# A change to a kernel

A Trainium2 kernel in raw Bass for eight cores. Each change is traced through the code before it is run; then its result is given, and at the end why.

## The inputs

From the reference program:

~~~python
D_MODEL = 1024
BATCH = 16
SEQ = 2048
DEPTH = 1
DEC_BATCH = 16
DEC_SEQ = 64
PAST_LEN = 4096
CHUNK = 64
N_MEM = 256
H_A = 8
DH_A = 64
BAND_CHUNKS = 8
WIN_A = BAND_CHUNKS * CHUNK
REL_CLIP = 128
H_B = 4
DH_B = 64
H_M = 4
DH_M = 128
D_A = H_A * DH_A
D_B = H_B * 2 * DH_B
D_M = H_M * DH_M
N_BRANCH = 3
D_IN = 3 * D_A + 3 * D_B + D_M + N_BRANCH * D_MODEL
D_FF = 2816
CONV_W = 3
Q_BLOCK = 128
EPS = 1e-6
NEG_INF = -1e30
def setup_inputs(seed: int = 0) -> dict:
    key = jax.random.key(seed)
    ks = iter(jax.random.split(key, 40))
    def nrm(shape, scale=1.0):
        return jax.random.normal(next(ks), shape, jnp.float32) * scale
    a_buf = min(WIN_A, PAST_LEN)
    return {
        "x_prompt": nrm((BATCH, SEQ, D_MODEL)),
        "x_sample": nrm((DEC_BATCH, DEC_SEQ, D_MODEL)),
        "mem_prompt": nrm((BATCH, N_MEM, D_MODEL)),
        "cache_a_k": nrm((DEPTH, DEC_BATCH, a_buf, H_A, DH_A)),
        "cache_a_v": nrm((DEPTH, DEC_BATCH, a_buf, H_A, DH_A)),
        "cache_b_k": nrm((DEPTH, DEC_BATCH, PAST_LEN, H_B, 2 * DH_B)),
        "cache_b_v": nrm((DEPTH, DEC_BATCH, PAST_LEN, H_B, 2 * DH_B)),
        "cache_mem_k": nrm((DEPTH, DEC_BATCH, N_MEM, H_M, DH_M)),
        "cache_mem_v": nrm((DEPTH, DEC_BATCH, N_MEM, H_M, DH_M)),
        "state_ffn_conv": nrm((DEPTH, DEC_BATCH, CONV_W - 1, D_FF)),
        "g_mix": 1.0 + nrm((DEPTH, D_MODEL), 0.02),
        "w_in": nrm((DEPTH, D_MODEL, D_IN), D_MODEL ** -0.5),
        "b_gate": nrm((DEPTH, N_BRANCH * D_MODEL), 0.02),
        "rel_bias": nrm((DEPTH, H_A, 2 * REL_CLIP + 1), 0.1),
        "lam_q": nrm((DEPTH, 2, DH_B), 0.1),
        "lam_k": nrm((DEPTH, 2, DH_B), 0.1),
        "g_sub": 1.0 + nrm((DEPTH, 2 * DH_B), 0.02),
        "g_mem": 1.0 + nrm((DEPTH, D_MODEL), 0.02),
        "w_mem_kv": nrm((DEPTH, D_MODEL, 2 * D_M), D_MODEL ** -0.5),
        "w_oa": nrm((DEPTH, D_A, D_MODEL), D_A ** -0.5),
        "w_ob": nrm((DEPTH, D_B, D_MODEL), D_B ** -0.5),
        "w_om": nrm((DEPTH, D_M, D_MODEL), D_M ** -0.5),
        "w_out": nrm((DEPTH, D_MODEL, D_MODEL), D_MODEL ** -0.5),
        "g_ffn": 1.0 + nrm((DEPTH, D_MODEL), 0.02),
        "w_up": nrm((DEPTH, D_MODEL, 2 * D_FF), D_MODEL ** -0.5),
        "w_conv": nrm((DEPTH, CONV_W, D_FF), CONV_W ** -0.5),
        "b_conv": nrm((DEPTH, D_FF), 0.02),
        "w_down": nrm((DEPTH, D_FF, D_MODEL), D_FF ** -0.5),
        "g_final": 1.0 + nrm((D_MODEL,), 0.02),
    }
~~~

## The kernel

This version passes the check below. Parts that the changes do not touch are left out, as marked.

~~~python
# ... lines 1 to 3 stand in the diff
import concourse.mybir as mybir
from concourse.bass_utils import run_bass_kernel_spmd
F32 = mybir.dt.float32
BF16 = mybir.dt.bfloat16
AF = mybir.ActivationFunctionType
ALU = mybir.AluOpType
AX = mybir.AxisListType
D = 1024
KD = 8
SEQ = 2048
TS = 512
NSTEP = SEQ // TS
DFF = 2816
NFF = 22
LPAST = 4096
EPS = 1e-6
LAM_INIT = 0.2
# ... lines 21 to 27 stand in the diff
class Signal:
    def __init__(self, handle):
        self.handle = handle
        self.count = 0
class Values:
# ... lines 33 to 43 left out
    def up(self, name, *events):
        s = self.sema(name)
        s.count += 1
        for ev in events:
            self.events[ev] = (name, s.count)
        return s.handle, 1
    def up_dma(self, name, *events):
        s = self.sema(name)
        s.count += 16
        for ev in events:
            self.events[ev] = (name, s.count)
        return s.handle, 16
    def also(self, name, event):
        self.events[event] = (name, self.sema(name).count)
    def has(self, *event):
        return self.known is not None and event in self.known.events
    def number(self, kind, key):
        of = self.numbers.setdefault(kind, {})
        of[key] = len(of)
        return of[key]
    def count(self, kind):
        return len(self.numbers.get(kind, {}))
    def of(self, kind, key):
        return self.numbers[kind][key]
# ... lines 68 to 72 left out
    def wait_ge(self, *event):
        if self.values.known is None:
            return
        name, value = self.values.known.events[event]
        if self.passed.get(name, 0) < value:
            self.passed[name] = value
            self.e.wait_ge(self.values.sema(name).handle, value)
# ... lines 80 to 88 left out
def program(nc, es, v):
    pe, act, dve, pool, sp = [Engine(e, v) for e in (nc.tensor, nc.scalar, nc.vector, nc.gpsimd, nc.sync)]
    def din(name, shape):
        return nc.dram_tensor(name, list(shape), F32, kind="ExternalInput").ap()
    def dout(name, shape):
        return nc.dram_tensor(name, list(shape), F32, kind="ExternalOutput").ap()
# ... lines 95 to 130 left out
    hT = sb("hT", [128, KD, TS], BF16)
# ... lines 132 to 141 left out
    stg = sb("stg", [128, 3, 512], F32)
# ... lines 143 to 147 left out
    psall = es.enter_context(nc.psum_tensor("ps", [128, 8, 512], F32))
    ps = [psall[:, i, :] for i in range(8)]
# ... lines 150 to 153 left out
    SAMPLE = 8
    prompt = lambda n: n < SAMPLE
    ntok = lambda n: TS if prompt(n) else 128
    tiles = lambda n: [(i * 128, 128) for i in range(4)] if prompt(n) else [(0, 64), (64, 64)]
    last_t = lambda n: prompt(n) and n % 4 == 3
# ... lines 159 to 169 left out
    load_no = {key: w for w, key in enumerate(loads)}
# ... lines 171 to 177 left out
    def wview(n, key, c0, K, ncol):
        return ring[:, load_no[(n, key)] % NRING, c0:c0 + K * ncol].rearrange("p (k c) -> p k c", k=K)
# ... lines 180 to 193 left out
    def cast_slot(e, by, w):
        idx = w
        if w >= len(SLOT_KEYS):
            return
        for x, (ix, c0, c1) in enumerate(pieces):
            if ix != idx or cast_by_act(c0) != (by == "a"):
                continue
            e.wait_ge("landed", x)
            if w >= NRING:
                e.wait_ge("slot", w - NRING)
                e.wait_ge("kept", w - NRING)
            dst = ring[:, w % NRING, c0:c1].rearrange("p (a c) -> p a c", c=512)
            if by == "a":
                act.e.activation(out=dst, in_=home(x, c1 - c0), func=AF.Copy).then_inc(*v.up("a_cast", ("cast", x), ("cast_a", idx)))
            else:
                dve.e.tensor_copy(out=dst, in_=home(x, c1 - c0)).then_inc(*v.up("d_cast", ("cast", x), ("cast_d", idx)))
    def s_pieces(idx):
        for x, (ix, c0, c1) in enumerate(pieces):
            if ix == idx:
                if x >= NHOME:
                    sp.wait_ge("cast", x - NHOME)
                sp.e.dma_start(out=home(x, c1 - c0), in_=wslots[idx, :, c0:c1].rearrange("p (a c) -> p a c", c=512)
                               ).then_inc(*v.up_dma("landed%d" % (x % NHOME), ("landed", x)))
    def s_keep(idx):
        c = slot_cols(SLOT_KEYS[idx])
        for by in ("cast_a", "cast_d"):
            sp.wait_ge(by, idx)
        sp.e.dma_start(out=wscr[idx, :, 0:c], in_=ring[:, idx % NRING, 0:c]).then_inc(*v.up_dma("kept%d" % (idx % NRING), ("kept", idx)))
    def begin(key):
        g = v.number("gemm", key)
        if g >= 7:
            pe.wait_ge("free", g - 7)
        return ps[g % 7]
    def all_free():
        g = v.count("gemm")
        for j in range(max(0, g - 7), g):
            pe.wait_ge("free", j)
# ... lines 231 to 237 left out
        kind, n, i = key[0], key[1], key[2]
# ... lines 239 to 243 left out
    def pool_copies(key):
        return staged(key) and key[0] in ("tva", "tvb", "tmv")
    def t_norm(kind, n, i, tsz):
# ... lines 247 to 249 left out
        if w:
            pe.wait_ge("bank7", w - 1)
# ... lines 252 to 262 left out
    def s_ahead(n, i):
        k = ahead_no[(n, i)]
        if k >= 3:
            pn, pi = ahead[k - 3]
            sp.wait_ge("xn", norm_no[("mix", pn, pi)])
        for f in (6, 7):
            sp.wait_ge("m", n - 1, f)
        if k % 3:
            sp.wait_ge("ffn", n - 1, NFF - 1)
        c0, tsz = tiles(n)[i]
        src = xp[n // 4, (n % 4) * TS + c0:(n % 4) * TS + c0 + tsz, :] if prompt(n) else xs[i, :, :]
        sp.e.dma_start(out=x_rows("mix", n, i)[0:tsz, :], in_=src).then_inc(*v.up_dma("ahead%d" % (k % 3), ("xin", "mix", n, i)))
# ... lines 275 to 277 left out
        if kind in ("mix", "mem"):
# ... lines 279 to 291 left out
    def a_hT(kind, n, i, c0, tsz):
        u = norm_no[(kind, n, i)]
        if by_act(i):
            act.wait_ge("tr", u)
            act.e.activation(out=hT[:, :, c0:c0 + tsz], in_=psT.rearrange("p (k c) -> p k c", k=KD)[:, :, 0:tsz],
                             func=AF.Copy).then_inc(*v.up("a_hT", ("hT", u), ("bank7", v.of("bank7", ("norm", u)))))
# ... lines 298 to 306 left out
    def d_hT(kind, n, i, c0, tsz):
        u = norm_no[(kind, n, i)]
        if not by_act(i):
            dve.wait_ge("tr", u)
            dve.e.tensor_copy(out=hT[:, :, c0:c0 + tsz], in_=psT.rearrange("p (k c) -> p k c", k=KD)[:, :, 0:tsz]
                              ).then_inc(*v.up("d_hT", ("hT", u), ("bank7", v.of("bank7", ("norm", u)))))
    def t_wait_hT(kind, n):
        for i in range(4 if kind == "mem" else len(tiles(n))):
            pe.wait_ge("hT", norm_no[(kind, n, i)])
    def a_stage(key, bk, tsz, ncol, dst):
        s = v.of("stg", key)
        if by_act(key[2]):
            act.wait_ge("full", key)
            if s >= 3:
                act.wait_ge("stored", s - 3)
                if v.has("vcopy", s - 3):
                    act.wait_ge("vcopy", s - 3)
            act.e.activation(out=stg[0:tsz, s % 3, 0:ncol], in_=bk[0:tsz, 0:ncol], func=AF.Copy
                             ).then_inc(*v.up("a_stg", ("stg", s), ("ev", key), freed(key)))
        act.wait_ge("stg", s)
        act.e.dma_start(out=dst, in_=stg[0:tsz, s % 3, 0:ncol]).then_inc(*v.up_dma("stored%d" % (s % 3), ("stored", s)))
    def d_stage(key, bk, tsz, ncol):
        s = v.of("stg", key)
        if not by_act(key[2]):
            dve.wait_ge("full", key)
            if s >= 3:
                dve.wait_ge("stored", s - 3)
                if v.has("vcopy", s - 3):
                    dve.wait_ge("vcopy", s - 3)
            dve.e.tensor_copy(out=stg[0:tsz, s % 3, 0:ncol], in_=bk[0:tsz, 0:ncol]
                              ).then_inc(*v.up("d_stg", ("stg", s), ("ev", key), freed(key)))
    def p_copy(key, dst, tsz):
        s = v.of("stg", key)
        pool.wait_ge("stg", s)
        pool.e.tensor_copy(out=dst, in_=stg[0:tsz, s % 3, :].rearrange("p (h d) -> p h d", h=dst.shape[1])).then_inc(*v.up("p_vcopy", ("vcopy", s), ("vrow", key)))
    def t_fm(key, wv, c0, K, rhs, ncols, kpart=128):
# ... lines 343 to 346 left out
    def t_tm(key, lhs, tsz, wv, ncol, K, waits=None):
        bk = begin(key)
        for k in range(K):
            if waits is not None:
# ... lines 351 to 353 left out
    def t_slot(n, key):
        w = load_no[(n, key)]
        if w < len(SLOT_KEYS):
            pe.wait_ge("cast_a", w)
            pe.wait_ge("cast_d", w)
        else:
            pe.wait_ge("ring", w)
    def t_slot_done(n, key):
        v.also("pe_gemm", ("slot", load_no[(n, key)]))
    def t_mem():
# ... lines 364 to 367 left out
        wv = wview(("mem", 0), ("mem", 0), 0, KD, 512)
# ... lines 369 to 375 left out
        wv = wview(("mem", 0), ("mem", 1), 0, KD, 512)
# ... lines 377 to 380 left out
    def a_mem():
# ... lines 382 to 385 left out
        for c in (0, 2):
            act.wait_ge("full", ("mk", 0, c))
            act.e.activation(out=mkT[:, c, :], in_=bank(("mk", 0, c))[:, :], func=AF.Copy
                             ).then_inc(*v.up("a_ev", ("ev", ("mk", 0, c)), freed(("mk", 0, c))))
        for kind, out in (("tmk", pm_k), ("tmv", pm_v)):
# ... lines 391 to 394 left out
    def d_mem():
# ... lines 396 to 398 left out
        cast_slot(dve, "d", 2)
        for c in (1, 3):
            dve.wait_ge("full", ("mk", 0, c))
            dve.e.tensor_copy(out=mkT[:, c, :], in_=bank(("mk", 0, c))[:, :]
                              ).then_inc(*v.up("d_ev", ("ev", ("mk", 0, c)), freed(("mk", 0, c))))
        for kind in ("tmk", "tmv"):
            if kind == "tmv":
                cast_slot(dve, "d", 3)
            for i in range(4):
                d_stage((kind, 0, i), bank((kind, 0, i)), 128, 512)
    def p_mem():
        for i in range(4):
            pool.e.dma_start(out=xt[:, i, :], in_=memp[i // 2, (i % 2) * 128:(i % 2 + 1) * 128, :]
                             ).then_inc(*v.up_dma("xin%d" % i, ("xin", "mem", 0, i)))
        pool.wait_ge("xn", norm_no[("mem", 0, 3)])
        pool.e.dma_start(out=gb[:, 2, :], in_=g4[3, :, :]).then_inc(*v.up_dma("gain2", ("gain", "fin", 0)))
# ... lines 415 to 418 left out
    def p_load_x(n, i):
        c0, tsz = tiles(n)[i]
        src = xp[n // 4, (n % 4) * TS + c0:(n % 4) * TS + c0 + tsz, :] if prompt(n) else xs[i, :, :]
# ... lines 422 to 425 left out
        pool.e.dma_start(out=xt[0:tsz, i, :], in_=src).then_inc(*v.up_dma("xin%d" % i, ("xres", n, i), *([("xin", "mix", 0, i)] if n == 0 else [])))
    def fm_dst(kind, n, c):
        if kind == "ka":
            return kaT[:, c, (n % 2) * TS:(n % 2) * TS + TS] if prompt(n) else kaT[:, c, 0:128]
        if kind == "kb":
            return kbT[:, c, (n % 4) * TS:(n % 4 + 1) * TS] if prompt(n) else kbT[:, c, 0:128]
        return U[:, {"qa": 0, "qb": 4, "qm": 8}[kind] + c, 0:ntok(n)]
    def tm_dram(kind, n, i):
        if not prompt(n):
            return {"tka": sa_k, "tva": sa_v}[kind][i, 448:512, :] if kind in ("tka", "tva") else {"tkb": sb_k, "tvb": sb_v}[kind][i, :, :]
        b, r = n // 4, (n % 4) * TS + i * 128
        if kind in ("tka", "tva"):
            return {"tka": pa_k, "tva": pa_v}[kind][b, i * 128:(i + 1) * 128, :]
# ... lines 439 to 445 stand in the diff
        return out
    def t_proj(n):
        t_wait_hT("mix", n)
        for kind, g, fm, tm in proj_parts(n):
            t_slot(n, ("in", g))
            wv = wview(n, ("in", g), 0, KD, 512)
            if fm:
                for c in range(4):
                    t_fm((kind, n, c), wv, c * 128, KD, lambda k: hT[:, k, 0:ntok(n)], ntok(n))
            if tm:
                for i, (c0, tsz) in enumerate(tiles(n)):
                    key = ("t" + kind, n, i)
                    if staged(key):
                        v.number("stg", key)
                    t_tm(key, lambda k: hT[:, k, c0:c0 + tsz], tsz, wv, 512, KD)
            t_slot_done(n, ("in", g))
    def a_proj(n):
        for kind, g, fm, tm in proj_parts(n):
            if n == 0:
                cast_slot(act, "a", load_no[(0, ("in", g))] + 2)
            if fm:
                for c in (0, 2):
                    act.wait_ge("full", (kind, n, c))
                    act.e.activation(out=fm_dst(kind, n, c), in_=bank((kind, n, c))[:, 0:ntok(n)], func=AF.Copy
                                     ).then_inc(*v.up("a_ev", ("ev", (kind, n, c)), freed((kind, n, c))))
            if tm:
                for i, (c0, tsz) in enumerate(tiles(n)):
                    key = ("t" + kind, n, i)
                    if staged(key):
                        a_stage(key, bank(key), tsz, 512, tm_dram("t" + kind, n, i))
                    elif by_act(i):
                        act.wait_ge("full", key)
                        act.e.activation(out=va[:, (4 * n + i) % 8, :, 0:64], in_=bank(key).rearrange("p (h d) -> p h d", h=8), func=AF.Copy
                                         ).then_inc(*v.up("a_ev", ("vrow", key), freed(key)))
    def d_proj(n):
        for kind, g, fm, tm in proj_parts(n):
            if n == 0:
                cast_slot(dve, "d", load_no[(0, ("in", g))] + 2)
            if fm:
                for c in (1, 3):
                    dve.wait_ge("full", (kind, n, c))
                    dve.e.tensor_copy(out=fm_dst(kind, n, c), in_=bank((kind, n, c))[:, 0:ntok(n)]
                                      ).then_inc(*v.up("d_ev", ("ev", (kind, n, c)), freed((kind, n, c))))
            if tm:
                for i, (c0, tsz) in enumerate(tiles(n)):
# ... lines 491 to 493 left out
                    elif not by_act(i):
                        dve.wait_ge("full", key)
                        dve.e.tensor_copy(out=va[:, (4 * n + i) % 8, :, 0:64], in_=bank(key).rearrange("p (h d) -> p h d", h=8)
                                          ).then_inc(*v.up("d_ev", ("vrow", key), freed(key)))
    def p_proj(n):
        if n == 1:
            pool.wait_ge("cast", len(pieces) - 1)
# ... lines 501 to 513 stand in the diff
    def items(n):
        t, out = n % 4, []
        for h in range(4):
            out.append(("M", h, 0, 0, 0, TS, h, True, True))
        for h in range(4):
            ks = [(4 * t + j, 128 * j) for j in range(4)] + [(kt, 0) for kt in range(4 * t)]
            for x, (kt, q0) in enumerate(ks):
                out.append(("B", h, kt, 0, q0, TS, 4 + h, x == 0, x == len(ks) - 1))
        for c in range(4):
            js = [j for j in (4, 5, 6, 7, 3, 2, 1, 0) if 4 * t - 4 + j >= 0]
            for x, j in enumerate(js):
                q0, q1 = (0, 128 * (j + 1)) if j <= 3 else (128 * (j - 4), TS)
                out.append(("A", c, 4 * t - 4 + j, j, q0, q1, 8 + c, x == 0, x == len(js) - 1))
        return out
    UNITS = [("M", h) for h in range(4)] + [("B", h) for h in range(4)] + [("A", c) for c in range(4)]
    def ends(its):
        return {it[6]: i for i, it in enumerate(its) if it[8]}
# ... lines 531 to 537 stand in the diff
        if kind == "A":
            return i // 2, (i % 2) * 130 + x * 65
        if kind == "M":
            return i // 2, (i % 2) * 129
        return (2 * i + x) // 3, ((2 * i + x) % 3) * 129
# ... lines 543 to 548 stand in the diff
        if i >= 2:
            pe.wait_ge("exp", n, i - 2)
        if kind == "M":
            pe.wait_ge("ev", ("qm", n, h))
            for x in range(2):
                m = pe.e.matmul(ps[s + x][:, 0:TS], lhsT=mkT[:, h, (2 * (n // 4) + x) * 128:(2 * (n // 4) + x + 1) * 128], rhs=U[:, 8 + h, :], start=True, stop=True)
# ... lines 555 to 560 stand in the diff
                m = pe.e.matmul(ps[s + x][:, q0:q1], lhsT=kT, rhs=U[r, h + (0 if kind == "A" else 4), q0:q1], start=True, stop=True)
        m.then_inc(*v.up("pe_qk", ("qk", n, i)))
    def t_pv(n, its, i, opened):
        kind, h, kt, j, q0, q1, u, first, last = its[i]
        w = v.number("pT", (n, i))
        if first:
            for b in range(O_BANKS[kind]):
# ... lines 568 to 573 stand in the diff
                b, c0 = o_block(kind, qt, x)
                vv = {"A": lambda: va[:, kt % 8, 2 * h + x, 0:65], "B": lambda: vb[:, kt, h, 0:129], "M": lambda: mv[:, 2 * (n // 4) + x, h, 0:129]}[kind]()
                fresh = (u, b) not in opened
                opened.add((u, b))
                m = pe.e.matmul(o_bank(n, u, b)[:, c0:c0 + vv.shape[1]], lhsT=pT[:, w % 4, x, qt * 128:(qt + 1) * 128], rhs=vv,
                                start=fresh, stop=last, skip_group_check=True)
        m.then_inc(*v.up("pe_pv", ("pv", n, i), ("pfree", w), *([("o", n, u)] if last else [])))
    def t_turn(n, u):
        w = v.number("bank7", ("ot", n, u))
        pe.wait_ge("onorm", n, u)
        pe.wait_ge("bank7", w - 1)
        for i in range(4):
            m = pe.e.transpose(out=psT[:, i * 128:(i + 1) * 128], in_=onorm[:, u % 2, i, :], identity=ident[:, :])
        m.then_inc(*v.up("pe_turn", ("turn", n, u)))
    def t_attn(n):
        its = items(n)
        if n == 0:
            pe.wait_ge("setup_d")
            pe.wait_ge("setup_p")
# ... lines 593 to 614 stand in the diff
    def a_exp(n, its, i):
        kind, h, kt, j, q0, q1, u, first, last = its[i]
        w, s = v.of("pT", (n, i)), 2 * (i % 2)
        act.wait_ge("qk", n, i)
        if w >= 4:
# ... lines 620 to 622 left out
        own = [("p", n, i)] if kind == "M" or kind == "B" and not diag(its[i], n) else []
# ... lines 624 to 627 left out
        o = kt - 4 * (n % 4) + 12
        if h == 0 and q0 < 256:
            act.e.activation(out=p(q0, 256), in_=sc(q0, 256), func=AF.Exp, bias=biasB0[:, 0, o:o + 1], scale=0.125)
        c0, bias = (max(q0, 256), biasB0[:, 1, o:o + 1]) if h == 0 else (q0, biasB[:, h, o:o + 1])
        act.e.activation(out=p(c0, TS), in_=sc(c0, TS), func=AF.Exp, bias=bias, scale=0.125
                         ).then_inc(*v.up("a_exp", ("exp", n, i), *own))
    def a_attn(n):
        its = items(n)
        for i in range(len(its) + 5):
            if i < len(its):
                a_exp(n, its, i)
            for u in at(its, i, 4):
                if UNITS[u][0] == "B":
                    r = ssb[:, u % 2, :]
                    act.wait_ge("ssq_b", n, u)
                    act.e.activation(out=r, in_=r, func=AF.Ln, bias=EPS, scale=1.0 / 128.0).then_inc(*v.up("a_sq", ("lnsq_b", n, u)))
                    act.wait_ge("lnsq_b", n, u)
                    act.e.activation(out=r, in_=r, func=AF.Exp, scale=-0.5).then_inc(*v.up("a_sq", ("rsub", n, u)))
    def d_mask(n, its, i):
        kind, h, kt, j, q0, q1, u, first, last = its[i]
        p = pT[:, v.of("pT", (n, i)) % 4, :, :]
# ... lines 649 to 653 left out
        elif kind == "A" and j >= 3:
# ... lines 655 to 658 left out
    def d_norm(n, u):
        kind, h = UNITS[u]
        slot = u % 2
        dve.wait_ge("o", n, u)
        if n or u >= 2:
            dve.wait_ge("turn", *((n, u - 2) if u >= 2 else (n - 1, u + 10)))
        first = [v.of("obank", (n, u, b)) for b in range(O_BANKS[kind])]
        if kind != "B":
            wd, ch = (65, 2) if kind == "A" else (129, 1)
            for b in range(2):
                blk = o_bank(n, u, b)[:, 0:2 * ch * wd].rearrange("p (e d) -> p e d", d=wd)
                z = zr[:, slot, b * 2 * ch:(b + 1) * 2 * ch]
                dve.e.reciprocal(out=z, in_=blk[:, :, wd - 1]).then_inc(*v.up("d_z", ("rz", n, u, b)))
                dve.wait_ge("rz", n, u, b)
                dve.e.tensor_tensor(out=onorm[:, slot, 2 * b:2 * b + 2, :].rearrange("p i (x d) -> p (i x) d", d=wd - 1), in0=blk[:, :, 0:wd - 1],
                                    in1=z.rearrange("p (e o) -> p e o", o=1).broadcast_to([128, 2 * ch, wd - 1]), op=ALU.mult
                                    ).then_inc(*v.up("d_on", ("ofree", first[b]), *([("onorm", n, u)] if b else [])))
            return
        d = wk[:, 3 + slot, :].rearrange("p (i d) -> p i d", i=4)
        blk = lambda i, x: o_bank(n, u, o_block("B", i, x)[0])[:, o_block("B", i, x)[1]:o_block("B", i, x)[1] + 129]
        for b in range(3):
            e = 2 if b == 2 else 3
            z = o_bank(n, u, b)[:, 0:e * 129].rearrange("p (e d) -> p e d", d=129)[:, :, 128]
            dve.e.reciprocal(out=zr[:, slot, 3 * b:3 * b + e], in_=z).then_inc(*v.up("d_z", ("rz", n, u, b)))
        dve.wait_ge("rz", n, u, 2)
        dve.e.tensor_scalar(out=zl[:, slot, :], in0=zr[:, slot, :].rearrange("p (i x) -> p i x", x=2)[:, :, 1], scalar1=nlam[:, 0:1], scalar2=None, op0=ALU.mult
                            ).then_inc(*v.up("d_z", ("zl", n, u)))
        for i in range(4):
            dve.e.tensor_scalar(out=d[:, i, :], in0=blk(i, 0)[:, 0:128], scalar1=zr[:, slot, 2 * i:2 * i + 1], scalar2=None, op0=ALU.mult
                                ).then_inc(*v.up("d_sub", ("o0", n, u, i)))
        dve.wait_ge("zl", n, u)
        for i in range(4):
            dve.wait_ge("o0", n, u, i)
            more = {0: [("ofree", first[0])], 2: [("ofree", first[1])], 3: [("ofree", first[2]), ("diff", n, u)]}.get(i, [])
            dve.e.scalar_tensor_tensor(out=d[:, i, :], in0=blk(i, 1)[:, 0:128], scalar=zl[:, slot, i:i + 1], in1=d[:, i, :],
# ... lines 694 to 698 left out
    def d_sub_b(n, u):
        d = wk[:, 3 + u % 2, :].rearrange("p (i d) -> p i d", i=4)
        dve.wait_ge("rsub", n, u)
        dve.wait_ge("ssq_b", n, u)
        for i in range(4):
            m = dve.e.scalar_tensor_tensor(out=onorm[:, u % 2, i, :], in0=d[:, i, :], scalar=ssb[:, u % 2, i:i + 1], in1=gsubr[:, :],
                                           op0=ALU.mult, op1=ALU.mult)
        m.then_inc(*v.up("d_on", ("onorm", n, u)))
    def d_attn(n):
# ... lines 708 to 714 stand in the diff
                d_norm(n, u)
            for u in at(its, i, 2):
                if UNITS[u][0] == "B":
                    d_ssq_b(n, u)
# ... lines 719 to 731 stand in the diff
                pool.e.memset(pT[0:64, v.of("pT", (n, i)) % 4, :, cc:cc + 64], 0.0).then_inc(*v.up("p_mask", ("p", n, i)))
            if kind == "B" and last:
                d = wk[:, 3 + u % 2, :]
                if u > 4:
                    pool.wait_ge("ssq_b", n, u - 1)
                pool.wait_ge("diff", n, u)
                pool.e.tensor_tensor(out=wk[:, 5, :], in0=d, in1=d, op=ALU.mult).then_inc(*v.up("p_sq", ("sq_b", n, u)))
    def items_sm(bb):
        return [("M", h, 0, mt, 0, 64, h, mt == 0, mt == 1) for h in range(4) for mt in range(2)]
# ... lines 741 to 747 left out
    def t_qk_m(its, i, tag, qc):
        kind, h, m, mt, q0, q1, u, first, last = its[i]
        if i >= 3:
            pe.wait_ge("exp", tag, i - 3)
        pe.e.matmul(ps[4 + i % 3][:, 0:q1], lhsT=mkT[:, h, mt * 128:(mt + 1) * 128], rhs=U[:, 8 + h, qc:qc + q1], start=True, stop=True
                    ).then_inc(*v.up("pe_qk", ("qk", tag, i)))
    def t_pv_m(its, i, tag):
        kind, h, m, mt, q0, q1, u, first, last = its[i]
        w = v.number("pT", (tag, i))
        bo, bz = ps[2 * (u % 2)], ps[2 * (u % 2) + 1]
        pe.wait_ge("p", tag, i)
        if first and u >= 2:
            pe.wait_ge("on", tag, u - 2)
        pe.e.matmul(bo[:, 0:q1], lhsT=mv[:, mt, h, 0:128], rhs=pT[:, w % 4, 0, 0:q1], start=first, stop=last, skip_group_check=True)
        pe.e.matmul(bz[:, 0:q1], lhsT=ones[:, :], rhs=pT[:, w % 4, 0, 0:q1], start=first, stop=last, skip_group_check=True
                    ).then_inc(*v.up("pe_pv", ("pv", tag, i), ("pfree", w), *([("oz", tag, u)] if last else [])))
    def t_sq(tag, h, ncols):
        w = v.number("bank7", ("sq", tag, h))
        pe.wait_ge("sq", tag, h)
        pe.wait_ge("bank7", w - 1)
        pe.e.matmul(ps[7][:, 0:ncols], lhsT=onesf[:, :], rhs=wk[:, 5, 0:ncols], start=True, stop=True
                    ).then_inc(*v.up("pe_sq", ("sqsum", tag, h)))
    def a_exp_m(its, i, tag):
        w = v.of("pT", (tag, i))
        act.wait_ge("qk", tag, i)
        act.wait_ge("pfree", w - 4)
        act.e.activation(out=pT[:, w % 4, 0, 0:64], in_=ps[4 + i % 3][:, 0:64], func=AF.Exp, scale=float(128 ** -0.5)
                         ).then_inc(*v.up("a_exp", ("exp", tag, i), ("p", tag, i)))
    def a_recip(tag, u, M, ncols, ahead):
# ... lines 777 to 783 left out
    def a_sub(tag, h, ncols, ahead):
# ... lines 785 to 788 left out
        act.e.activation(out=wk[:, 5, 0:ncols], in_=ps[7][:, 0:ncols], func=AF.Ln, bias=EPS, scale=1.0 / 128.0
                         ).then_inc(*v.up("a_sq", ("sqln", tag, h), ("bank7", v.of("bank7", ("sq", tag, h)))))
# ... lines 791 to 807 left out
    def t_ktr(x):
        w, q = v.number("bank7", ("k", x)), k_no[x]
        pe.wait_ge("kin", q)
        pe.wait_ge("bank7", w - 1)
# ... lines 812 to 819 left out
    def k_ready(e, x):
        bb, kind, j = x
        q = k_no[x]
        e.wait_ge("ktr", q)
        if kind == "M":
            if bb:
                e.wait_ge("qk", ("sm", 0), 7)
            else:
                e.wait_ge("qk", 7, len(items(7)) - 1)
        elif q >= 2 and KSEQ[q - 2][1] != "M":
            e.wait_ge("kuse", q - 2)
    def a_kT(x):
        if by_act(k_no[x]):
            k_ready(act, x)
            dst, src = k_dst(x)
            act.e.activation(out=dst, in_=src, func=AF.Copy
                             ).then_inc(*v.up("a_kT", ("kT", k_no[x]), ("bank7", v.of("bank7", ("k", x)))))
    def d_kT(x):
        if not by_act(k_no[x]):
            k_ready(dve, x)
            dst, src = k_dst(x)
            dve.e.tensor_copy(out=dst, in_=src).then_inc(*v.up("d_kT", ("kT", k_no[x]), ("bank7", v.of("bank7", ("k", x)))))
    def p_kin(x):
        bb, kind, j = x
# ... lines 844 to 847 left out
        pool.e.dma_start(out=ktile[:, q % 2, :], in_=src).then_inc(*v.up_dma("kin%d" % (q % 2), ("kin", q)))
        if kind == "M":
            if bb and j == 0:
                pool.wait_ge("pv", ("sm", 0), 7)
            elif j == 0:
                pool.wait_ge("pv", 7, len(items(7)) - 1)
            pool.e.dma_start(out=mv[:, j, :, 0:128], in_=cmv[bb, j * 128:(j + 1) * 128, :].rearrange("p (h d) -> p h d", h=4)).then_inc(*v.up_dma("mvin%d" % j, ("mvin", bb, j)))
# ... lines 855 to 859 left out
        pool.e.dma_start(out=vtile[:, q % 2, :], in_=src).then_inc(*v.up_dma("vin%d" % (q % 2), ("vin", q)))
    def t_sA(bb):
        qc = bb * 64
        if bb == 0:
            all_free()
            for kind in ("ka", "kb", "qa", "qb", "qm"):
                for c in range(4):
                    pe.wait_ge("ev", (kind, SAMPLE, c))
            for kind in ("tva", "tvb"):
                for i in range(2):
                    pe.wait_ge("vrow", (kind, SAMPLE, i))
# ... lines 871 to 873 left out
        for j in range(5):
# ... lines 875 to 879 left out
            for par in range(2):
# ... lines 881 to 883 left out
                elif bb == 0:
                    pe.wait_ge("exp", 7, len(items(7)) - 1)
# ... lines 886 to 905 left out
    def a_sA(bb):
# ... lines 907 to 922 left out
        act.e.activation(out=wk[:, 0, :], in_=ps[1][:, 0:512], func=AF.Ln).then_inc(*v.up("a_rz", ("slnz", "A", bb)))
# ... lines 924 to 990 left out
    def a_sB(bb):
# ... lines 992 to 1007 left out
        act.e.activation(out=wk[:, 0, :], in_=ps[1][:, 0:512], func=AF.Ln).then_inc(*v.up("a_rz", ("slnz", "B", bb)))
# ... lines 1009 to 1012 left out
    def d_sB(bb):
# ... lines 1014 to 1027 left out
        dve.e.tensor_tensor(out=wk[:, 2, :], in0=ps[0][:, 0:512], in1=wk[:, 0, :], op=ALU.mult).then_inc(*v.up("d_on", ("son", "B", bb)))
# ... lines 1029 to 1031 left out
    def t_sM(bb):
        its, tag = items_sm(bb), ("sm", bb)
        for mt in range(2):
            t_ktr((bb, "M", mt))
            pe.wait_ge("kT", k_no[(bb, "M", mt)])
# ... lines 1037 to 1046 left out
        its, tag = items_sm(bb), ("sm", bb)
# ... lines 1048 to 1053 left out
    def d_sM(bb):
        its, tag = items_sm(bb), ("sm", bb)
        for mt in range(2):
            d_kT((bb, "M", mt))
        for i, it, done in with_finish(its):
            for d in done:
                u = d[6]
                dve.wait_ge("rz", tag, u)
                dve.e.tensor_tensor(out=omT[:, u, bb * 64:bb * 64 + 64], in0=ps[2 * (u % 2)][:, 0:64], in1=wk[:, u % 2, 0:64],
# ... lines 1063 to 1066 left out
    def t_merge(n):
        c = ntok(n)
        if not prompt(n):
            pe.wait_ge("exp", ("sm", 1), 7)
        for f in range(8):
            key = ("mg", f)
            t_slot(n, key)
            if f == 0 and prompt(n):
                for u in range(12):
                    pe.wait_ge("oT", n, u)
            elif f == 0:
# ... lines 1078 to 1080 left out
            t_fm(("oa", n, f), wview(n, key, 0, 4, 128), 0, 4, lambda k: oaT[:, k, 0:c], c)
            t_fm(("ob", n, f), wview(n, key, 512, 4, 128), 0, 4, lambda k: obT[:, k, 0:c], c)
            t_fm(("om", n, f), wview(n, key, 1024, 4, 128), 0, 4, lambda k: omT[:, k, 0:c], c)
            for bb in range(3):
                t_fm(("gt", n, f, bb), wview(n, key, 1536, KD, 384), bb * 128, KD, lambda k: hT[:, k, 0:c], c)
            t_slot_done(n, key)
        so = [wview(n, ("out", cg), 0, KD, 512) for cg in range(2)]
        for cg in range(2):
            t_slot(n, ("out", cg))
        for i, (c0, tsz) in enumerate(tiles(n)):
            for cg in range(2):
                t_tm(("out", n, i, cg), lambda k: U[:, k, c0:c0 + tsz], tsz, so[cg], 512, KD, waits=lambda k: ("m", n, k))
            if i >= 2:
                t_norm("ffn", n, i - 2, tsz)
        for cg in range(2):
            t_slot_done(n, ("out", cg))
    def a_merge(n):
        c = ntok(n)
        for f in range(8):
            if n == 0:
                cast_slot(act, "a", load_no[(0, ("mg", f))] + 2)
            for bb in range(3):
                key = ("gt", n, f, bb)
                act.wait_ge("full", key)
                if f >= 2:
                    act.wait_ge("m", n, f - 2)
                elif prompt(n):
                    act.wait_ge("onorm", n, 7)
                else:
                    act.wait_ge("on", ("sm", 1), 3)
                act.e.activation(out=wk[:, (f % 2) * 3 + bb, 0:c], in_=bank(key)[:, 0:c], func=AF.Sigmoid,
                                 bias=bg[:, bb * 8 + f:bb * 8 + f + 1]).then_inc(*v.up("a_gate", ("gate", n, f, bb), freed(key)))
    def d_merge(n):
        c = ntok(n)
        for f in range(8):
            if n == 0:
                cast_slot(dve, "d", load_no[(0, ("mg", f))] + 2)
            for bb, kind in enumerate(("oa", "ob", "om")):
                key = (kind, n, f)
                g = wk[:, (f % 2) * 3 + bb, 0:c]
                dve.wait_ge("gate", n, f, bb)
                dve.wait_ge("full", key)
                dve.e.tensor_tensor(out=g, in0=bank(key)[:, 0:c], in1=g, op=ALU.mult).then_inc(*v.up("d_gate", ("gmul", n, f, bb), freed(key)))
        if n == 0:
            cast_slot(dve, "d", load_no[(0, ("up", 0))])
# ... lines 1126 to 1135 left out
        if n == 0:
            cast_slot(dve, "d", load_no[(0, ("up", 1))])
        if prompt(n):
# ... lines 1139 to 1151 left out
    def segs(n):
        return [(0, TS, 0)] if prompt(n) else [(0, 64, 0), (64, 64, 1)]
    def t_up(n, keys, c0, c1):
        for kind, cc in keys:
            key = (kind, n, cc)
            t_slot(n, ("up", cc // 2))
            if c0 == 0:
                begin(key)
            wv = wview(n, ("up", cc // 2), 0 if kind == "ua" else 2048, KD, 256)
            for k in range(KD):
                m = pe.e.matmul(bank(key)[:, c0:c1], lhsT=wv[:, k, (cc % 2) * 128:(cc % 2 + 1) * 128], rhs=hT[:, k, c0:c1],
                                start=(k == 0), stop=(k == KD - 1), skip_group_check=True)
# ... lines 1164 to 1167 left out
    def t_ffn(n):
        c = ntok(n)
        groups = [(kind, cc) for cc in range(NFF) for kind in ("ua", "ug")]
        if prompt(n):
            for i in range(2):
                pe.wait_ge("hT", norm_no[("ffn", n, i)])
# ... lines 1174 to 1195 left out
        for cg in range(2):
            for part, (k0, k1) in enumerate(DN_K):
                t_slot(n, ("dn", cg, part))
                wv = wview(n, ("dn", cg, part), 0, k1 - k0, 512)
# ... lines 1200 to 1214 left out
    def a_ffn(n):
# ... lines 1216 to 1242 left out
        if last_t(n) or not prompt(n):
            for _, _, hb in segs(n):
# ... lines 1245 to 1247 left out
                act.wait_ge("stored", s - 3)
                if v.has("vcopy", s - 3):
                    act.wait_ge("vcopy", s - 3)
                act.e.activation(out=stg[0:NFF, s % 3, 0:256], in_=bank(key)[0:NFF, 0:256], func=AF.Copy
                                 ).then_inc(*v.up("a_stg", ("stg", s), freed(key)))
                act.wait_ge("stg", s)
                dst = (pconv[n // 4] if prompt(n) else sconv[hb]).rearrange("j (c p) -> c j p", p=128)
                act.e.dma_start(out=dst, in_=stg[0:NFF, s % 3, 0:256].rearrange("c (j p) -> c j p", j=2)
                                ).then_inc(*v.up_dma("stored%d" % (s % 3), ("stored", s)))
# ... lines 1257 to 1335 left out
    def a_fin(n):
        for i, (c0, tsz) in enumerate(tiles(n)):
            a_stats("fin", n, i, tsz)
            act.wait_ge("yfin", n, i)
            dst = y_p[n // 4, (n % 4) * TS + c0:(n % 4) * TS + c0 + tsz, :] if prompt(n) else y_s[i, :, :]
            act.e.dma_start(out=dst, in_=xt[0:tsz, i, :]).then_inc(*v.up_dma("stored_y%d" % i, ("stored_y", n, i)))
# ... lines 1342 to 1353 left out
    def s_setup():
        sp.e.dma_start(out=gb[:, 2, :], in_=g4[1, :, :]).then_inc(*v.up_dma("gainm", ("gain", "mem", 0)))
        s_pieces(0)
        sp.e.dma_start(out=gb[:, 0, :], in_=g4[0, :, :]).then_inc(*v.up_dma("gain0", ("gain", "mix", 0)))
        for name, dst, src in (("identf", identf, ident_d[:, :]), ("rbfar", rbfar, rbfar_d[:, :]), ("bg", bg, bgT[:, :]),
# ... lines 1359 to 1363 left out
            sp.e.dma_start(out=out, in_=src).then_inc(*v.up_dma("const", ("const",)))
        sp.e.dma_start(out=rel, in_=relT_d[:, :, :]).then_inc(*v.up_dma("rel", ("rel",)))
        sp.e.dma_start(out=gb[:, 1, :], in_=g4[2, :, :]).then_inc(*v.up_dma("gain1", ("gain", "ffn", 0)))
    def p_setup():
        pool.e.dma_start(out=ident[:], in_=ident_d[:, :]).then_inc(*v.up_dma("ident", ("ident",)))
# ... lines 1369 to 1473 left out
    def gpsimd_program():
        p_setup()
        for n in range(9):
            if prompt(n) and n % 4 == 0:
# ... lines 1478 to 1484 left out
            if prompt(n):
# ... lines 1486 to 1491 left out
    def sync_program():
        s_setup()
        for w, (n, key) in enumerate(loads):
# ... lines 1495 to 1500 left out
            else:
                if w < len(SLOT_KEYS) + 2:
                    s_keep(w - 2)
                if w < len(SLOT_KEYS) + NRING:
                    sp.wait_ge("kept", w - NRING)
                sp.wait_ge("slot", w - NRING)
                sp.wait_ge("kept", idx)
                sp.e.dma_start(out=ring[:, w % NRING, 0:c], in_=wscr[idx, :, 0:c]).then_inc(*v.up_dma("ring%d" % (w % NRING), ("ring", w)))
# ... lines 1509 to 1516 left out
                    s_ahead(n + 1, 3)
            if (n, key) == (8, ("in", 5)):
                for i in range(2):
                    sp.e.dma_start(out=sa_k[i, 0:448, :], in_=cak[i, 64:512, :]).then_inc(*v.up_dma("stored_c", ("stored_c",)))
                    sp.e.dma_start(out=sa_v[i, 0:448, :], in_=cav[i, 64:512, :]).then_inc(*v.up_dma("stored_c", ("stored_c",)))
# ... lines 1522 to 1529 stand in the diff
    tensor_program()
    scalar_program()
    vector_program()
    gpsimd_program()
    sync_program()
_CACHE = {}
def lay_slots(w_in, w_mem, w_oa, w_ob, w_om, w_out, w_up, w_down):
    def cols(W, c0, c1, k0=0, k1=None):
        W = np.asarray(W, dtype=np.float32)
        W = W[k0 * 128:W.shape[0] if k1 is None else k1 * 128, c0:c1]
        return W.reshape(-1, 128, c1 - c0).transpose(1, 0, 2)
    out = np.zeros((len(SLOT_KEYS), 128, RING_COLS), dtype=np.float32)
    for idx, key in enumerate(SLOT_KEYS):
        kind, i = key[:2]
        if kind in ("mem", "in", "out"):
            parts = [cols({"mem": w_mem, "in": w_in, "out": w_out}[kind], i * 512, (i + 1) * 512)]
        elif kind == "mg":
            parts = [cols(W, i * 128, (i + 1) * 128) for W in (w_oa, w_ob, w_om)]
            parts.append(np.concatenate([cols(w_in, c0, c0 + 128) for c0 in (3584 + i * 128, 4608 + i * 128, 5632 + i * 128)], axis=2))
        elif kind == "up":
# ... lines 1550 to 1606 left out
~~~

## The check

Each version is built for the chip and then run in the instruction-level simulator with its race detector on. The run must end, and the outputs must be finite and agree with the reference within bounds. A version can fail by a data race, a semaphore race, a deadlock, NaN or inf, wrong values, a read of memory that it has not written, or a refusal by the build. The simulator fills memory that was never written with NaN and refuses most reads of bytes that still belong to an earlier tile.

## Change 1, to the kernel above

~~~diff
--- before.py
+++ after.py
@@ -1,3 +1,4 @@
+import functools
 import numpy as np
 from contextlib import ExitStack
 import concourse.bass as bass
@@ -21,7 +22,7 @@
 NRING = 3
 RING_COLS = 4608
 DN_K = ((0, 8), (8, 16), (16, 22))
-PROJ = (("ka", 1), ("va", 2), ("qa", 0), ("kb", 4), ("vb", 5), ("qm", 6), ("qb", 3))
+PROJ = (("kb", 4), ("vb", 5), ("qm", 6), ("qb", 3), ("ka", 1), ("va", 2), ("qa", 0))
 SLOT_KEYS = [("mem", 0), ("mem", 1)] + [("in", g) for _, g in PROJ] + [("mg", f) for f in range(8)] + [("out", 0), ("out", 1)] \
     + [("up", c) for c in range(NFF // 2)] + [("dn", cg, part) for cg in range(2) for part in range(3)]
 SLOPES = [2.0 ** (-8.0 * (h + 1) / 4.0) for h in range(4)]
@@ -439,7 +440,7 @@
         return {"tkb": pb_k, "tvb": pb_v}[kind][b, r:r + 128, :]
     def proj_parts(n):
         out = []
-        for kind, g in PROJ:
+        for kind, g in PROJ[:4] if runs_late(n) else PROJ:
             fm = kind in ("ka", "kb", "qa", "qb", "qm")
             tm = kind in ("kb", "va", "vb") or (kind == "ka" and (last_t(n) or not prompt(n)))
             out.append((kind, g, fm, tm))
@@ -501,13 +502,11 @@
             pool.wait_ge("cast", len(pieces) - 2)
             pool.e.memset(va[:, 4:8, :, 64:65], 1.0)
             pool.e.memset(vb[:, 4:16, :, 128:129], 1.0).then_inc(*v.up("p_set", ("ones_again",)))
-        for kind in ("va", "vb"):
+        for kind in ("vb",) if prompt(n) else ("vb", "va"):
             for i, (c0, tsz) in enumerate(tiles(n)):
                 key = ("t" + kind, n, i)
-                if not pool_copies(key):
-                    continue
                 if prompt(n):
-                    dst = va[:, (4 * n + i) % 8, :, 0:64] if kind == "va" else vb[:, (4 * n + i) % 16, :, 0:128]
+                    dst = vb[:, (4 * n + i) % 16, :, 0:128]
                 else:
                     dst = va[0:64, i, :, 0:64] if kind == "va" else vb[0:64, i, :, 0:128]
                 p_copy(key, dst, tsz)
@@ -531,7 +530,6 @@
     def at(its, i, late):
         return [u for u, last in ends(its).items() if last + (late if isinstance(late, int) else late[UNITS[u][0]]) == i]
     TURN = {"A": 2, "B": 5, "M": 2}
-    EMPTY = {"A": 3, "B": 6, "M": 3}
     def diag(it, n):
         return it[0] == "B" and it[2] >= 4 * (n % 4)
     def o_block(kind, i, x):
@@ -543,6 +541,74 @@
     O_BANKS = {"A": 2, "B": 3, "M": 2}
     def o_bank(n, u, b):
         return ps[4 + v.of("obank", (n, u, b)) % 3]
+    def late(n):
+        rows = [("tka", i) for i in range(4)] if last_t(n) else []
+        return [("ka", c) for c in range(4)] + rows + [("tva", i) for i in range(4)] + [("qa", c) for c in range(4)]
+    @functools.lru_cache(None)
+    def bank7_plan(n):
+        its = items(n)
+        total, count = (KD * len(late(n)), 16 * (n % 4 + 1) - 3) if runs_late(n) else (0, 1)
+        plan, turns, x = [], [], 0
+        for i in range(len(its) + 12):
+            turns += at(its, i, TURN)
+            ops, share = [], (min(max(i - 3, 0), count) * total + count - 1) // count
+            while not (ops and ops[-1][1] is not None and (ops[-1][0] == "turn" or ops[-1][1] % KD == KD - 1)):
+                if turns and x % KD == 0:
+                    ops.append(("turn", turns.pop(0)))
+                elif x < share:
+                    ops.append(("late", x))
+                    x += 1
+                else:
+                    break
+            plan.append(ops)
+        assert x == total and not turns
+        return plan
+    def emptied(n, i):
+        return [op for op in bank7_plan(n)[i - 1] if op[0] == "turn" or op[1] % KD == KD - 1] if i else []
+    def runs_late(n):
+        return prompt(n) and n % 4 > 0
+    def t_bank7(n, i):
+        for what, x in bank7_plan(n)[i]:
+            if what == "turn":
+                t_turn(n, x)
+                continue
+            kind, j = late(n)[x // KD]
+            k = x % KD
+            key = ("in", {"ka": 1, "tka": 1, "tva": 2, "qa": 0}[kind])
+            wv = wview(n, key, 0, KD, 512)
+            if k == 0:
+                t_slot(n, key)
+                w = v.number("bank7", (kind, n, j))
+                pe.wait_ge("bank7", w - 1)
+            if kind in ("ka", "qa"):
+                m = pe.e.matmul(ps[7][:, :], lhsT=wv[:, k, j * 128:(j + 1) * 128], rhs=hT[:, k, :], start=(k == 0), stop=(k == KD - 1))
+            else:
+                m = pe.e.matmul(ps[7][:, :], lhsT=hT[:, k, j * 128:(j + 1) * 128], rhs=wv[:, k, :], start=(k == 0), stop=(k == KD - 1))
+            if k == KD - 1:
+                if last_t(n) and kind in ("tka", "tva"):
+                    v.number("stg", (kind, n, j))
+                m.then_inc(*v.up("pe_late", ("late", kind, n, j)))
+                if (kind, j) in (("tva", 3), ("qa", 3), ("tka" if last_t(n) else "ka", 3)):
+                    v.also("pe_late", ("slot", load_no[(n, key)]))
+    def d_late(n, kind, j):
+        dve.wait_ge("late", kind, n, j)
+        free = ("bank7", v.of("bank7", (kind, n, j)))
+        if last_t(n) and kind in ("tka", "tva"):
+            st = v.of("stg", (kind, n, j))
+            dve.wait_ge("stored", st - 3)
+            if v.has("vcopy", st - 3):
+                dve.wait_ge("vcopy", st - 3)
+            dve.e.tensor_copy(out=stg[:, st % 3, :], in_=ps[7][:, :]).then_inc(*v.up("d_stg", ("stg", st), *([free] if kind == "tka" else [])))
+        if kind == "tva":
+            dve.e.tensor_copy(out=va[:, (4 * n + j) % 8, :, 0:64], in_=ps[7].rearrange("p (h d) -> p h d", h=8)
+                              ).then_inc(*v.up("d_late", ("vrow", (kind, n, j)), free))
+        elif kind in ("ka", "qa"):
+            dve.e.tensor_copy(out=fm_dst(kind, n, j), in_=ps[7][:, :]).then_inc(*v.up("d_late", ("ev", (kind, n, j)), free))
+    def p_late(n, kind, j):
+        if last_t(n) and kind in ("tka", "tva"):
+            st = v.of("stg", (kind, n, j))
+            pool.wait_ge("stg", st)
+            pool.e.dma_start(out=tm_dram(kind, n, j), in_=stg[:, st % 3, :]).then_inc(*v.up_dma("late_out%d" % (st % 3), ("stored", st)))
     def t_qk(n, its, i):
         kind, h, kt, j, q0, q1, u, first, last = its[i]
         s = 2 * (i % 2)
@@ -555,6 +621,8 @@
         else:
             if first:
                 pe.wait_ge("ev", ("qa" if kind == "A" else "qb", n, h))
+                if kind == "A":
+                    pe.wait_ge("ev", ("ka", n, h))
             for x in range(2):
                 r = slice(64 * x, 64 * x + 64)
                 kT = kaT[r, h, (kt % 8) * 128:(kt % 8) * 128 + 128] if kind == "A" else kbT[r, h, kt * 128:(kt + 1) * 128]
@@ -568,6 +636,9 @@
                 g = v.number("obank", (n, u, b))
                 if g >= 3:
                     pe.wait_ge("ofree", g - 3)
+            if kind == "A":
+                for r in range(4):
+                    pe.wait_ge("vrow", ("tva", n, r))
         pe.wait_ge("p", n, i)
         for x in range(2):
             for qt in range(q0 // 128, q1 // 128):
@@ -593,22 +664,20 @@
         elif n == 1:
             pe.wait_ge("ones_again")
         all_free()
-        for kind in ("ka", "kb"):
-            for c in range(4):
-                pe.wait_ge("ev", (kind, n, c))
-        for kind in ("tva", "tvb"):
-            for i in range(4):
+        for i in range(4):
+            for kind in ("kb",) if runs_late(n) else ("kb", "ka"):
+                pe.wait_ge("ev", (kind, n, i))
+            for kind in ("tvb",) if runs_late(n) else ("tvb", "tva"):
                 pe.wait_ge("vrow", (kind, n, i))
         opened = set()
         t_qk(n, its, 0)
         t_qk(n, its, 1)
-        for i in range(len(its) + 6):
+        for i in range(len(its) + 12):
             if i < len(its):
                 if i + 2 < len(its):
                     t_qk(n, its, i + 2)
                 t_pv(n, its, i, opened)
-            for u in at(its, i, TURN):
-                t_turn(n, u)
+            t_bank7(n, i)
         pe.wait_ge("exp", n, len(its) - 1)
         for g in range(v.count("obank") - 3, v.count("obank")):
             pe.wait_ge("ofree", g)
@@ -708,7 +777,7 @@
         its = items(n)
         if n:
             dve.wait_ge("ffn", n - 1, NFF - 1)
-        for i in range(len(its) + 7):
+        for i in range(len(its) + 12):
             if i < len(its):
                 d_mask(n, its, i)
             for u in at(its, i, 1):
@@ -719,13 +788,19 @@
             for u in at(its, i, 4):
                 if UNITS[u][0] == "B":
                     d_sub_b(n, u)
-            for u in at(its, i, EMPTY):
+            for what, u in emptied(n, i):
+                if what == "late":
+                    d_late(n, *late(n)[u // KD])
+                    continue
                 dve.wait_ge("turn", n, u)
                 dst = (omT, obT, oaT)[u // 4][:, u % 4, :]
                 dve.e.tensor_copy(out=dst, in_=psT[:, 0:512]).then_inc(*v.up("d_oT", ("oT", n, u), ("bank7", v.of("bank7", ("ot", n, u)))))
     def p_attn(n):
         its = items(n)
         for i, (kind, h, kt, j, q0, q1, u, first, last) in enumerate(its):
+            for what, x in bank7_plan(n)[i]:
+                if what == "late" and x % KD == KD - 1:
+                    p_late(n, *late(n)[x // KD])
             if kind == "A" and j < 3:
                 cc = 64 * (2 * j + 1)
                 pool.wait_ge("exp", n, i)
@@ -1522,8 +1597,8 @@
             if (n, key) == (8, ("in", 1)):
                 sp.wait_ge("full", ("cs", 7, 0))
                 sp.e.dma_start(out=ahist[:, :, :, :], in_=sconvT[:, :, :, :]).then_inc(*v.up_dma("hist_in", ("hist_in",)))
-        for s in range(3):
-            sp.wait_ge("stored", max(x for x in range(v.count("stg")) if x % 3 == s))
+        for s in range(v.count("stg")):
+            sp.wait_ge("stored", s)
         for i in range(4):
             sp.wait_ge("stored_y", 8 if i < 2 else 7, i)
         sp.wait_ge("stored_c")
~~~

### Trace

1. The hunks in order.
- `functools` is imported.
- `PROJ` is reordered to kb, vb, qm, qb, ka, va, qa. `SLOT_KEYS`, and with it the slot order, follows.
- `proj_parts` keeps only `PROJ[:4]` when `runs_late(n)`, which means n = 1, 2, 3, 5, 6, 7.
- `p_proj` copies only vb for prompts, and vb then va for the sample. The `pool_copies` filter goes.
- `EMPTY` goes.
- New helpers schedule ka, tka, tva and qa gemms through PSUM bank 7 inside attention. They add semaphores `pe_late`, `d_late` and `late_out0..2`.
- `t_qk` and `t_pv` gain waits on ka and tva for A units.
- `t_attn` waits for less up front and calls `t_bank7`. Loops run to `len(its) + 12`.
- `d_attn` drains by `emptied`, and `p_attn` calls `p_late`.
- The sync tail waits on every `stored`.

2. Ring slots. For a late n the loads are kb, vb, qm, qb, ka, va, qa, mg0. With `NRING` 3, the loads of ka, va and qa wait for the slots of vb, qm and qb, all closed by `t_slot_done` in `t_proj`. The three late weights are then resident together. mg0 waits for ka's slot, set by `v.also("pe_late", ("slot", load_no[(n, key)]))` after `v.up` of the group that uses ka's weights last. That is `("ka", 3)`, or `("tka", 3)` at n = 3 and 7, and `late` lists tka after ka. Nothing in attention needs mg0, so no cycle forms here.

3. Can the plan finish before A needs it? PE is in order, so the first A `t_qk` must follow the late gemms it waits on. At n%4 = 1, `its` has 4 + 32 + 32 = 68 entries. A starts at 36, so its `t_qk` is issued in trip 34. Total is 96 matmuls, count 29.
- Trips 2 to 5: turns of units 0 to 3, x = 0.
- Trip 6: share 10, stops at x = 8. Trip 7: share 14, x = 14. Trip 8: x = 16.
- Trip 15: x = 40. Trip 16: turn of unit 4. Trip 24: x is 64, turn of unit 5.
- Trip 31: x = 93. Trip 32: the turn of unit 6 is due, but 93 is inside a group, so x goes to 96. Trip 33: that turn.
All late work is issued by trip 32, before 34.

4. At n%4 = 2: total 96, count 45, first A `t_qk` in trip 50. Trip 44 reaches 88, 45 turns unit 6, 46 gives 92, 48 gives 96. At n%4 = 3: total 16·8 = 128, count 61, first A `t_qk` in trip 66. Trip 56 reaches 112, 57 turns, 58 gives 116, 64 gives 128. Both are in time, so the asserted `x == total` holds, and the remaining turns fit in the 12 extra trips.

5. Bank 7 ownership. Each plan trip ends at its first turn or finished group, so at most one emptying falls in a trip. A group takes its number at k = 0 and waits `bank7` w−1. A turn enters only at `x % KD == 0`. DVE drains trip i−1's operation in its trip i. Its numbers come from PE's program order, so the chain has no gap. With total 0 (n = 0 and 4) the plan holds turns only, drained one trip later, which is what `EMPTY` gave.

6. Does DVE circle with PE? A late start in PE trip i needs a drain from DVE trip i or earlier. DVE trip i first needs `exp` i, from a `t_qk` issued in PE trip i−2, and `o` from PE trip i−1. The drain needs `late` from PE trip i−1. `d_norm`'s `turn` of u−2 comes earlier: unit 6 turns at 33 while unit 8 is normalised at 44. Every edge points back.

7. Two reads at n = 3 and 7 for tva: `stg` copy first, then the `va` copy carrying `free`. Could PE overwrite bank 7 before the first copy is done? The Trainium skill gives VectorE a strict FIFO queue and says a later instruction does not start until the pipe drains, so the second copy's completion follows the first's reads. For tka, the `stg` copy itself carries `free`.

8. Staging ring. `d_late` waits `stored` st−3, and `vcopy` st−3 if there was one (a tvb of the same n). `p_late` waits `stg` st, then issues its DMA on `late_out%d`. A second DMA on the same `late_out` needs st, hence `stored` st−3, so increments of one semaphore never mix. The cs and later stages wait `stored` s−3 by event, whichever semaphore holds it. The tail waits every number, covering both families.

9. Pool blocking: `p_late` in trip i waits for DVE's trip i+1. Before draining there, DVE may need `sq_b` for a B ending at i−1, already issued in Pool trip i−1. Pool masks serve only A, after every late trip. No wait closes a loop.

10. Overwritten operands. `kaT` half n%2 and `va` slots (4n+j)%8 served no attention later than n−1. `d_late` waits `late`, and matmuls complete in program order, so those reads are done. `U[:, 0:4]` was last read by PE in the output projection among printed lines; other `U` users lie in omitted lines. `hT` is still the mix tile, since the ffn norm's transposes come later on PE. For slots 4 to 7, `va` column 64 comes from `ones_again`, and `d_late` writes only 0:64.

11. Readers. A units wait `("qa", n, h)` and the new `("ka", n, h)` at `first`. Unit h reads only row h of `kaT`. `t_pv` waits all four tva rows. For n%4 = 0, ka and tva are still waited for before attention, and the loop `for i in range(4)` covers the same four c and i values. Earlier chunks were waited for in their own n.

12. `p_proj`. At n = 0 and 4 va goes straight from PSUM by ACT or DVE in `a_proj`/`d_proj`, giving `vrow`. In the sample, stages come as tkb, tvb, tka, tva, and Pool copies vb before va, matching. The body of `staged` is omitted; every prompt tvb must reach `pb_v`, which fits copying it unconditionally.

13. Legality. ka: stationary `[128,128]`, moving `hT[:, k, :]`, 512 fp32 columns, one bank. tka/tva: stationary `hT` columns, moving 512 weights. The groups open with start at k = 0 and stop at k = 7, alone in bank 7; interleaved attention matmuls use banks 0 to 6. Pool touches only SBUF and DRAM. Five semaphores are added; the full number cannot be formed.

14. Sync hooks. `(8, ("in", 1))` now follows `("in", 5)`; it waits on n = 7's cs only and feeds `hist_in`. Where the `s_ahead` calls sit is omitted in part.

15. No fault follows from the printed lines. The riskiest access is the bank 7 gemm among the turns, closed by `pe.wait_ge("bank7", w - 1)`. Next is A's first use of ka, closed by `pe.wait_ge("ev", ("ka", n, h))` with the plan done by trips 32, 48 and 64. The forecast is a pass, with residual risk in omitted lines.

Verdict before the run: it passes the check (chance of passing: 86 in 100).

### Result

The version passed the check. It also gave the right result on a Trainium2 chip.

## Why change 1 passed

A near version deadlocked:

~~~text
DeadlockException: Deadlock detected!
simulate(): machine quiescent with 5 timeline(s) still parked — deadlock:
  Core 0: DVE waits for PE, PE waits for DVE.
  Core 0: DVE is stuck at I-27404 (EventSemaphore, just before kernel.py:781): m_pe_turn (Sem119) is 2 and must be >= 3. PE I-521 (Matmult, kernel.py:637) would add 1, but comes 4 instructions after I-517, where PE is stuck; 93 more instructions would add to it.
  Core 0: PE is stuck at I-517 (EventSemaphore, just before kernel.py:637): m_d_late (Sem122) is 0 and must be >= 1. DVE I-27410 (TensorCopy, kernel.py:586) would add 1, but comes 6 instructions after I-27404, where DVE is stuck; 95 more instructions would add to it.
[cut]
~~~

From that version to this one (the hunks that bear on the fault; 5 others are left out):

~~~diff
--- before.py
+++ after.py
@@ -440,5 +441,5 @@
     def proj_parts(n):
         out = []
-        for kind, g in PROJ[:4] if prompt(n) else PROJ:
+        for kind, g in PROJ[:4] if runs_late(n) else PROJ:
             fm = kind in ("ka", "kb", "qa", "qb", "qm")
             tm = kind in ("kb", "va", "vb") or (kind == "ka" and (last_t(n) or not prompt(n)))
@@ -530,5 +531,4 @@
         return [u for u, last in ends(its).items() if last + (late if isinstance(late, int) else late[UNITS[u][0]]) == i]
     TURN = {"A": 2, "B": 5, "M": 2}
-    EMPTY = {"A": 3, "B": 6, "M": 3}
     def diag(it, n):
         return it[0] == "B" and it[2] >= 4 * (n % 4)
@@ -545,12 +545,32 @@
         rows = [("tka", i) for i in range(4)] if last_t(n) else []
         return [("ka", c) for c in range(4)] + rows + [("tva", i) for i in range(4)] + [("qa", c) for c in range(4)]
-    def late_span(n, i):
-        first, count, total = 4, 16 * (n % 4 + 1) - 3, KD * len(late(n))
-        p = i - first
-        return range(p * total // count, (p + 1) * total // count) if 0 <= p < count else range(0)
-    def late_done(n, i):
-        return [late(n)[x // KD] for x in late_span(n, i) if x % KD == KD - 1]
-    def t_late(n, i):
-        for x in late_span(n, i):
+    @functools.lru_cache(None)
+    def bank7_plan(n):
+        its = items(n)
+        total, count = (KD * len(late(n)), 16 * (n % 4 + 1) - 3) if runs_late(n) else (0, 1)
+        plan, turns, x = [], [], 0
+        for i in range(len(its) + 12):
+            turns += at(its, i, TURN)
+            ops, share = [], (min(max(i - 3, 0), count) * total + count - 1) // count
+            while not (ops and ops[-1][1] is not None and (ops[-1][0] == "turn" or ops[-1][1] % KD == KD - 1)):
+                if turns and x % KD == 0:
+                    ops.append(("turn", turns.pop(0)))
+                elif x < share:
+                    ops.append(("late", x))
+                    x += 1
+                else:
+                    break
+            plan.append(ops)
+        assert x == total and not turns
+        return plan
+    def emptied(n, i):
+        return [op for op in bank7_plan(n)[i - 1] if op[0] == "turn" or op[1] % KD == KD - 1] if i else []
+    def runs_late(n):
+        return prompt(n) and n % 4 > 0
+    def t_bank7(n, i):
+        for what, x in bank7_plan(n)[i]:
+            if what == "turn":
+                t_turn(n, x)
+                continue
             kind, j = late(n)[x // KD]
             k = x % KD
@@ -646,17 +666,17 @@
         all_free()
         for i in range(4):
-            pe.wait_ge("ev", ("kb", n, i))
-            pe.wait_ge("vrow", ("tvb", n, i))
+            for kind in ("kb",) if runs_late(n) else ("kb", "ka"):
+                pe.wait_ge("ev", (kind, n, i))
+            for kind in ("tvb",) if runs_late(n) else ("tvb", "tva"):
+                pe.wait_ge("vrow", (kind, n, i))
         opened = set()
         t_qk(n, its, 0)
         t_qk(n, its, 1)
-        for i in range(len(its) + 6):
+        for i in range(len(its) + 12):
             if i < len(its):
                 if i + 2 < len(its):
                     t_qk(n, its, i + 2)
                 t_pv(n, its, i, opened)
-            t_late(n, i)
-            for u in at(its, i, TURN):
-                t_turn(n, u)
+            t_bank7(n, i)
         pe.wait_ge("exp", n, len(its) - 1)
         for g in range(v.count("obank") - 3, v.count("obank")):
@@ -758,16 +776,11 @@
     def d_attn(n):
         its = items(n)
-        if n == 0:
-            cast_slot(dve, "d", load_no[(0, ("in", 0))])
         if n:
             dve.wait_ge("ffn", n - 1, NFF - 1)
-        for i in range(len(its) + 7):
+        for i in range(len(its) + 12):
             if i < len(its):
                 d_mask(n, its, i)
             for u in at(its, i, 1):
                 d_norm(n, u)
-            if i:
-                for kind, j in late_done(n, i - 1):
-                    d_late(n, kind, j)
             for u in at(its, i, 2):
                 if UNITS[u][0] == "B":
@@ -776,5 +789,8 @@
                 if UNITS[u][0] == "B":
                     d_sub_b(n, u)
-            for u in at(its, i, EMPTY):
+            for what, u in emptied(n, i):
+                if what == "late":
+                    d_late(n, *late(n)[u // KD])
+                    continue
                 dve.wait_ge("turn", n, u)
                 dst = (omT, obT, oaT)[u // 4][:, u % 4, :]
~~~

Bank 7 serves both the onorm transposes and the late `ka`/`tka`/`tva`/`qa` gemms. The easiest break is a turn entering in the middle of a late group. The turn waits `bank7` w−1, which is that group's draining copy. The copy needs the group's last matmul, which stands behind the turn on PE. `if turns and x % KD == 0:` keeps turns out of open groups, and `emptied` drains in the same plan's order.

The near version had no such test. At n = 0 (2 turns made, the one awaited and 93 more are all 96 turns of the eight prompt steps, and no late group's drain has run) `late_span` gave trip 4 range(0, 7), since 96 // 13 = 7. The turn of unit 2 is due in trip 4, right after those seven matmuls. The eighth, x = 7, came in trip 5. The passing version also runs no late gemms at n = 0 and 4, but that alone would not mend it: at n = 1 the old span puts three matmuls of a group (96 // 29) before the turn of unit 2 in trip 4.

The message fits. PE I-517 waits `m_d_late` >= 1, and I-521, four instructions later, is the last of the turn's four transposes. DVE had seen turns 0 and 1 (`m_pe_turn` 2) and waited for the third, ahead of the drain I-27410. PE would have been stuck even without DVE's wait, because the drain needs a matmul queued behind the turn.

The deciding rule comes from the code and the message: an engine waiting on its queue cannot reach a later instruction that the wait depends on.

The trace in hindsight. The forecast was right. Step 5 decided it with "A turn enters only at `x % KD == 0`". Steps 3 and 4 recount correctly: late work ends in trips 32, 48 and 64, before 34, 50 and 66. Step 7 is false in "a later instruction does not start until the pipe drains": the Trainium skill adds that a VectorE instruction that is not held starts earlier, so strict FIFO order is what that step had. The result settles the staging and semaphore-budget doubts for the runs made. Step 10 on other `U` users, step 12 on `staged`, and step 14 on `s_ahead` rested on left-out lines.

To carry over. When a change lets two streams of work share one PSUM bank by numbered turns on one in-order engine, check that neither stream can take its number inside the other's unfinished accumulation group, trip by trip.
